# A change to a kernel

A Trainium2 kernel in Tile for eight cores. Each change is traced through the code before it is run; then its result is given, and at the end why.

## The inputs

From the reference program:

~~~python
D_MODEL = 1024
BATCH = 1
SEQ = 512
DEPTH = 1
CHUNK = 64
HEAD_DIM = 64
HA_Q = 8
HA_KV = 2
HA_GROUP = HA_Q // HA_KV
WINDOW = 128
WIN_CHUNKS = WINDOW // CHUNK
HB = 8
B_PAST_CHUNKS = 8
B_BAND = (B_PAST_CHUNKS + 1) * CHUNK
REL_CLIP = 256
T5_BUCKETS = 32
T5_MAX_DIST = 128
N_GROUPS = 4
EXPERTS_PER_GROUP = 8
EXPERT_FF = 256
TOP_K = 2
EPS = 1e-6
NEG = -1e30
N_BRANCH = 2
A_Q = HA_Q * HEAD_DIM
A_KV = HA_KV * HEAD_DIM
B_W = HB * HEAD_DIM
IN_COLS = A_Q + 2 * A_KV + 3 * B_W
SPLITS = (A_Q, A_Q + A_KV, A_Q + 2 * A_KV, A_Q + 2 * A_KV + B_W, A_Q + 2 * A_KV + 2 * B_W)
kernel_name = "hybrid_chunk_causal_swa_sink_relpos_hier_moe"
_drawn_inputs = setup_float32
def setup_float32(seed: int = 0) -> dict:
    key = jax.random.key(0)
    ks = jax.random.split(key, 24)
    f32 = jnp.float32
    nrm = lambda k, shape, scale: jax.random.normal(k, shape, f32) * scale
    L, D = DEPTH, D_MODEL
    return {
        "x": nrm(ks[0], (BATCH, SEQ, D), 1.0),
        "t5_table": nrm(ks[1], (T5_BUCKETS, HA_Q), 0.5),
        "mix_norm_g": 1.0 + nrm(ks[2], (L, D), 0.05),
        "w_in": nrm(ks[3], (L, D, IN_COLS), D ** -0.5),
        "attn_sinks": nrm(ks[4], (L, HA_Q), 0.5),
        "relpos_table": nrm(ks[5], (L, 2 * REL_CLIP + 1, HB), 0.5),
        "w_branch_a": nrm(ks[6], (L, A_Q, D), A_Q ** -0.5),
        "w_branch_b": nrm(ks[7], (L, B_W, D), B_W ** -0.5),
        "w_gate": nrm(ks[8], (L, D, N_BRANCH * D), D ** -0.5),
        "b_gate": nrm(ks[9], (L, N_BRANCH * D), 0.1),
        "w_out": nrm(ks[10], (L, D, D), D ** -0.5),
        "ffn_norm_g": 1.0 + nrm(ks[11], (L, D), 0.05),
        "w_router_group": nrm(ks[12], (L, D, N_GROUPS), D ** -0.5),
        "b_router_group": nrm(ks[13], (L, N_GROUPS), 0.01),
        "w_router_expert": nrm(ks[14], (L, D, N_GROUPS * EXPERTS_PER_GROUP), D ** -0.5),
        "b_router_expert": nrm(ks[15], (L, N_GROUPS * EXPERTS_PER_GROUP), 0.01),
        "w_expert_gate": nrm(ks[16], (L, N_GROUPS, EXPERTS_PER_GROUP, D, EXPERT_FF), D ** -0.5),
        "w_expert_up": nrm(ks[17], (L, N_GROUPS, EXPERTS_PER_GROUP, D, EXPERT_FF), D ** -0.5),
        "w_expert_down": nrm(ks[18], (L, N_GROUPS, EXPERTS_PER_GROUP, EXPERT_FF, D), EXPERT_FF ** -0.5),
        "final_norm_g": 1.0 + nrm(ks[19], (D,), 0.05),
    }
def setup_float32(seed=0):
    import zlib
    import numpy as np
    out = dict(_drawn_inputs(seed))
    spreads = {}
    factors = {'attn_sinks': 8.0, 'b_gate': 2.931, 'b_router_group': 10.859, 'b_router_expert': 3.198}
    for name, (base, spread) in spreads.items():
        noise = np.random.default_rng([zlib.crc32(name.encode()), seed]).standard_normal(out[name].shape)
        drawn = base * np.exp(spread * noise) if base else spread * noise
        out[name] = __import__('jax').numpy.asarray(drawn.astype(out[name].dtype))
    for name, factor in factors.items():
        out[name] = (out[name] * factor).astype(out[name].dtype)
    return out
def setup_inputs():
    return {k: jnp.asarray(v).astype(jnp.bfloat16) for k, v in setup_float32(0).items()}
~~~

## The kernel

This version passes the check below. Parts that the changes do not touch are left out, as marked.

~~~python
import numpy as np
import ml_dtypes
from concourse import bass, mybir
from concourse.libnrt import PhysicalAddress, logical_to_physical_core_id
from concourse.replica_groups import get_dma_mask_from_physical
BF = mybir.dt.bfloat16
F32 = mybir.dt.float32
I32 = mybir.dt.int32
G = [list(range(8))]
A8 = ("core_a", "core_b", "hbm")
ACT = mybir.ActivationFunctionType
ALU = mybir.AluOpType
AX = mybir.AxisListType
NEG = -1e30
EPS = 1e-6
CAP = 64
BIG = 2.0 ** 60
def input_shard_spec():
    return {
        "t5_table": (None, A8),
        "attn_sinks": (None, A8),
        "relpos_table": (None, None, A8),
        "w_gate": (None, None, A8),
        "b_gate": (None, A8),
    }
def t5_bucket(rel):
    n, ret = abs(rel), 16 if rel > 0 else 0
    return ret + (n if n < 8 else 8 + sum(n >= e for e in (12, 16, 23, 32, 46, 64, 91)))
def host_consts():
    hot = np.zeros((32, 384))
    for j in range(384):
        hot[t5_bucket(127 - j), j] = 1.0
    ident = np.eye(128)
    return [a.astype(ml_dtypes.bfloat16) for a in (np.concatenate([ident, ident[::-1]], axis=1), hot)]
def kernel(tc, ins, outs):
    nc = tc.nc
    out = outs[0]
    x = ins["x"]
    E = mybir.EngineType
    Sync, NoSync = mybir.DependencyClass.Sync, mybir.DependencyClass.NoSync
    with tc.sbuf_pool(name="sb", bufs=1) as pool, tc.psum_pool(name="ps", bufs=1) as pp:
        def sb(name, shape, dt=BF, tag=None, bufs=1):
            return pool.tile(list(shape), dt, name=name, tag=tag or name, bufs=bufs)
        def bank(name="m"):
            return pp.tile([128, 512], F32, name="m_" + name, tag="m", bufs=5)
        def obank(name):
            return pp.tile([128, 512], F32, name="o_" + name, tag="o", bufs=1)
        def tbank(name="t"):
            return pp.tile([128, 1024], BF, name="t_" + name, tag="t", bufs=2)
        def after(d, trig, why, cls=Sync):
            tc.add_manual_dep(d.ins, trig.ins.name, mybir.DependencyInfo(cls, mybir.DependencyReason.DATA), reason=why)
# ... lines 52 to 55 left out
        OG = [sb("OG%d" % i, [128, 8, 256]) for i in range(2)]
        shared = [gAll[:], oAll[:], Hall[0][:], mall[:], wall[:], Hall[1][:]] + [r[:] for r in recv] + [o[:] for o in OG] + [fall[:]]
        with tc.manual_schedule(engines={E.SP, E.PE, E.Activation, E.DVE, E.Pool}), \
# ... lines 59 to 61 left out
            def send(i, dst, src, **kw):
                inc[i] = cc.remote_dma_broadcast_einops(dst, src, remote_sem=sem[i], **kw)
                return cc.last_trigger
            def receive(i):
                cc.wait_inc(sem[i], inc[i], acquire=[shared[i]])
            def exchange(i, dst, src, **kw):
                t = send(i, dst, src, **kw)
                receive(i)
                return t
            c1, chot = host_consts()
            c1d, hotd = nc.inline_tensor(c1, name="kc1"), nc.inline_tensor(chot, name="khot")
            tiny = sb("tiny", [128, 2], F32)
            nc.vector.memset(tiny[:], 0.0)
            nc.scalar.activation(tiny[:, 1:2], tiny[:, 0:1], ACT.Exp)
            hot, t5, cI = sb("hot", [32, 384]), sb("t5", [32, 1]), sb("cI", [128, 256])
            nc.scalar.dma_start(out=hot[:], in_=hotd[:, :])
            nc.scalar.dma_start(out=t5[:], in_=ins["t5_table"][:, :])
            nc.scalar.dma_start(out=cI[:], in_=c1d[:, :])
            ident, flip = cI[:, 0:128], cI[:, 128:256]
            tab = ins["relpos_table"]
            ext = tc.dram_tile([768], BF, name="ext")
            nc.scalar.dma_start(out=ext[0:513], in_=tab[0, :, 0])
            xs = sb("xs", [128, 4, 1024], tag="big0")
            xv = x[0].rearrange("(t p) d -> p t d", p=128)
            for t in range(4):
                nc.sync.dma_start(out=xs[:, t, :], in_=xv[:, t, :])
            pid = nc.sync.partition_id()
            wq = sb("wq", [128, 8, 6, 64])
            w_in = ins["w_in"][0].rearrange("(k p) n -> p k n", p=128)
            r64 = pid * 64
            g64 = (pid // 4) * 64
            offs = (r64, r64 + 768, g64 + 512, r64 + 1280, g64 + 640, r64 + 1792)
            for i in (2, 3, 0, 1, 4, 5):
                off = offs[i]
                nc.sync.dma_start(out=wq[:, :, i, :], in_=w_in[:, :, bass.ds(off, 64)])
            wg = sb("wg", [128, 8, 256])
            smr = sb("smr", [18, 128])
            nc.gpsimd.dma_start(out=smr[0:8, :], in_=ins["mix_norm_g"][0].rearrange("(k p) -> k p", p=128))
            nc.gpsimd.dma_start(out=smr[16:18, :], in_=ins["b_gate"][0].rearrange("(k p) -> k p", p=128))
            nc.gpsimd.dma_start(out=smr[8:16, :], in_=ins["ffn_norm_g"][0].rearrange("(k p) -> k p", p=128))
            nc.gpsimd.dma_start(out=ext[513:768].unsqueeze(1), in_=tab[0, 512:513, :].broadcast_to([255, 1]))
            sinkr, row0 = sb("sinkr", [128, 1]), sb("row0", [128, 128])
            nc.gpsimd.memset(sinkr[:], 0.0)
            nc.gpsimd.dma_start(out=sinkr[0:1, :], in_=ins["attn_sinks"][:, :])
            nc.gpsimd.memset(row0[:], 0.0)
            nc.gpsimd.memset(row0[0:1, :], 1.0)
            mhalf = sb("mhalf", [128, 1], F32)
            nc.gpsimd.memset(mhalf[:], -0.5)
            warm = sb("warm", [128, 512])
            nc.vector.memset(warm[:], 0.0)
            def heat(n):
                wps = obank("warm")
                for _ in range(n):
                    nc.tensor.matmul(wps[:], lhsT=warm[:, 0:128], rhs=warm[:], start=True, stop=True)
            ss, rr = sb("ss", [128, 4], F32), sb("rr", [128, 4], F32)
            hn = sb("hn", [128, 4, 1024], tag="big1")
            hT = sb("hT", [128, 8, 512], tag="big2")
            junk, junkv = sb("junk", [128, 1024]), sb("junkv", [128, 1024], tag="gt", bufs=2)
            gT = sb("gT", [128, 18], F32)
            def square(t):
                if t:
                    nc.scalar.activation(junk[:], xs[:, t, :], ACT.Square, scale=1.0 / 32, accum_out=ss[:, t:t + 1])
                else:
                    nc.vector.scalar_tensor_tensor(junkv[:], xs[:, t, :], 1.0 / 1024, xs[:, t, :], op0=ALU.mult, op1=ALU.mult,
                                                   accum_out=ss[:, t:t + 1])
            def rstd(t):
                nc.gpsimd.tensor_scalar(rr[:, t:t + 1], ss[:, t:t + 1], EPS, None, op0=ALU.add)
                nc.gpsimd.tensor_tensor(rr[:, t:t + 1], rr[:, t:t + 1], mhalf[:], op=ALU.pow)
            heat(7)
            vps = bank("va")
            nc.tensor.matmul(vps[0:1, 0:384], lhsT=t5[:], rhs=hot[:], start=True, stop=True)
            square(0)
            rstd(0)
            va = sb("va", [1, 384])
            nc.vector.tensor_copy(va[:], vps[0:1, 0:384])
            vext = tc.dram_tile([384], BF, name="vext")
            nc.gpsimd.dma_start(out=vext[:].unsqueeze(0), in_=va[:])
            square(1)
            rstd(1)
            square(2)
            rstd(2)
            heat(2)
            smp = tbank("sm")
            nc.tensor.transpose(smp[:, 0:18], smr[:], ident[0:18, 0:18])
            nc.vector.tensor_copy(gT[:], smp[:, 0:18])
            square(3)
            rstd(3)
            TB, TA = sb("TB", [128, 512]), sb("TA", [128, 256])
            eap, vap = ext[:], vext[:]
            nc.sync.dma_start(out=TB[:], in_=bass.AP(tensor=eap.tensor, offset=eap.offset + 129, ap=[[1, 128], [1, 512]]))
            nc.sync.dma_start(out=TA[:], in_=bass.AP(tensor=vap.tensor, offset=vap.offset, ap=[[1, 128], [1, 256]]))
            nc.sync.dma_start(out=wg[:], in_=ins["w_gate"][0].rearrange("(k p) n -> p k n", p=128))
            hbg = sb("hbg", [128, 2], F32)
            nc.gpsimd.tensor_scalar(hbg[:], gT[:, 16:18], 0.5, None, op0=ALU.mult)
            nc.gpsimd.memset(TB[0:64, 0:64], NEG)
            nc.gpsimd.memset(TA[0:64, 0:64], NEG)
            nc.gpsimd.memset(TA[64:128, 128:256], NEG)
            nc.gpsimd.memset(TA[0:64, 192:256], NEG)
            identF, pair0 = sb("identF", [128, 128], F32), sb("pair", [128, 2, 64], F32)
            nc.gpsimd.tensor_copy(identF[:], ident)
            nc.gpsimd.tensor_tensor(pair0[:, 0], ident[:, 0:64], ident[:, 64:128], op=ALU.add)
            nc.gpsimd.tensor_scalar(pair0[:, 1], pair0[:, 0], 1.0 / 1024, None, op0=ALU.mult)
            nc.gpsimd.tensor_copy(pair0[:, 0], pair0[:, 1])
            quad, e256 = sb("quad", [128, 4, 32], F32), sb("e256", [128, 1], F32)
            for q in range(4):
                nc.gpsimd.tensor_tensor(quad[:, q], pair0[:, 0, 0:32], pair0[:, 0, 32:64], op=ALU.add)
            nc.gpsimd.memset(e256[:], EPS * 256)
            quad = quad[:].rearrange("p a b -> p (a b)")
            pair, identF = pair0[:].rearrange("p a b -> p (a b)"), identF[:]
            ones, tri, dup = sb("ones", [64, 128]), sb("tri", [64, 2, 64]), sb("dup", [64, 2, 64])
            iota = sb("iota", [128, 64, 4])
            nc.gpsimd.memset(ones[:], 1.0)
            for i in range(2):
                nc.gpsimd.affine_select(out=tri[:, i, :], in_=ones[:, 0:64], pattern=[[1, 64]], compare_op=ALU.is_ge, fill=0.0,
                                        base=0, channel_multiplier=-1)
                nc.gpsimd.tensor_scalar(dup[:, i, :], ident[0:64, 0:64], 1024.0, None, op0=ALU.mult)
            nc.gpsimd.iota(iota[:], pattern=[[1, 64], [0, 4]], base=1, channel_multiplier=0, allow_small_or_imprecise_dtypes=True)
            tri, dup, ones = tri[:].rearrange("p a b -> p (a b)"), dup[:].rearrange("p a b -> p (a b)"), ones[:]
            wab = sb("wab", [128, 8, 1024])
            d = nc.sync.dma_start(out=wab[0:64], in_=ins["w_branch_a"][0].rearrange("(r p) n -> p r n", p=64))
            nc.sync.dma_start(out=wab[64:128], in_=ins["w_branch_b"][0].rearrange("(r p) n -> p r n", p=64))
            wo = sb("wo", [128, 8, 1024])
            wov = ins["w_out"][0].rearrange("(k p) n -> p k n", p=128)
            xres, gg = sb("xres", [128, 512]), sb("gg", [128, 256])
            wre, wrg, rb = sb("wre", [128, 8, 32]), sb("wrg", [128, 8, 4]), sb("rb", [64, 36])
            for h in range(2):
                hs = slice(h * 64, h * 64 + 64)
                c = slice(h * 512, h * 512 + 512)
                nc.sync.dma_start(out=xres[hs, :], in_=x[0, bass.ds(pid * 64, 64), c])
            nc.sync.dma_start(out=wrg[:], in_=ins["w_router_group"][0].rearrange("(p k) n -> p k n", k=8))
            nc.sync.dma_start(out=wre[:], in_=ins["w_router_expert"][0].rearrange("(p k) n -> p k n", k=8))
            nc.sync.dma_start(out=rb[:, 0:4], in_=ins["b_router_group"][:, :].broadcast_to([64, 4]))
            nc.sync.dma_start(out=rb[:, 4:36], in_=ins["b_router_expert"][:, :].broadcast_to([64, 32]))
            nc.sync.dma_start(out=wo[:, 0:4], in_=wov[:, 0:4])
            wge, wue, wde = sb("wge", [128, 8, 4, 256]), sb("wue", [128, 8, 4, 256]), sb("wde", [128, 2, 4, 1024])
            def wload(name, e):
                dst = {"w_expert_gate": wge, "w_expert_up": wue, "w_expert_down": wde}[name]
                src = ins[name][0].rearrange("g e (k p) n -> (g e) p k n", p=128)
                return nc.sync.dma_start(out=dst[:, :, e, :], in_=src[bass.ds(pid * 4 + e, 1)].squeeze(0))
            wload("w_expert_gate", 0)
            nc.sync.dma_start(out=wo[:, 4:6], in_=wov[:, 4:6])
            for q in range(4):
                nc.sync.dma_start(out=gg[q * 32:q * 32 + 32, :],
                                  in_=ins["final_norm_g"][q * 256:q * 256 + 256].unsqueeze(0).broadcast_to([32, 256]))
            wr = sb("wr", [128, 8, 36])
            nc.gpsimd.tensor_scalar(wr[:, :, 0:4], wrg[:], BIG, None, op0=ALU.mult)
            nc.gpsimd.tensor_scalar(rb[:, 0:4], rb[:, 0:4], BIG, None, op0=ALU.mult)
            nc.gpsimd.tensor_copy(wr[:, :, 4:36], wre[:])
            gap = gT[:, 0:8].unsqueeze(2).broadcast_to([128, 8, 128])
            tps = {}
            def norm_a(t):
                nc.vector.tensor_scalar(hn[:, t, :], xs[:, t, :], rr[:, t:t + 1], None, op0=ALU.mult)
                ta = pp.tile([128, 1024], BF, name="xa", tag="m", bufs=5)
                tb = pp.tile([128, 1024], BF, name="xb", tag="m", bufs=5)
                tps[t] = (ta, tb)
                for k in range(8):
                    o = ta[:, k * 128:(k + 1) * 128] if k < 3 else tb[:, (k - 3) * 128:(k - 2) * 128]
                    nc.tensor.transpose(o, hn[:, t, k * 128:(k + 1) * 128], ident)
            def norm_b(t):
                cols = slice(t * 128, t * 128 + 128)
                ta, tb = tps[t]
                for k in range(3):
                    nc.scalar.activation(hT[:, k, cols], ta[:, k * 128:(k + 1) * 128], ACT.Copy, scale=gT[:, k:k + 1])
                nc.vector.tensor_tensor(hT[:, 3:, cols], tb[:, 0:640].rearrange("p (k n) -> p k n", n=128), gap[:, 3:, :], op=ALU.mult)
            qT, kT, vv = sb("qT", [128, 512]), sb("kT", [128, 512]), sb("vv", [128, 4, 128])
            pk = {}
            def kproj(t):
                if t % 2 == 0:
                    pk[0] = bank("k")
                o = pk[0][:, (t % 2) * 128:(t % 2) * 128 + 128]
                for k in range(8):
                    nc.tensor.matmul(o, lhsT=wq[:, k, 2:4, :], rhs=hT[:, k, t * 128:t * 128 + 128], start=k == 0, stop=k == 7)
                if t % 2:
                    nc.scalar.activation(kT[:, (t - 1) * 128:(t + 1) * 128], pk[0][:, 0:256], ACT.Copy)
            def qproj(t0, n):
                p = bank("q")
                cols = slice(t0 * 128, (t0 + n) * 128)
                for k in range(8):
                    nc.tensor.matmul(p[:, 0:n * 128], lhsT=wq[:, k, 0:2, :], rhs=hT[:, k, cols], start=k == 0, stop=k == 7)
                nc.scalar.activation(qT[:, cols], p[:, 0:n * 128], ACT.Copy, scale=0.125)
            def vproj(t0, n):
                p = pp.tile([128, 512], F32, name="v", tag="t", bufs=2)
                for t in range(t0, t0 + n):
                    o = p[:, (t - t0) * 128:(t - t0 + 1) * 128]
                    for k in range(8):
                        nc.tensor.matmul(o, lhsT=hT[:, k, t * 128:t * 128 + 128], rhs=wq[:, k, 4:6, :], start=k == 0, stop=k == 7)
                nc.vector.tensor_copy(vv[:, t0:t0 + n, :].rearrange("p a d -> p (a d)"), p[:, 0:n * 128])
            oT = sb("oT", [128, 512])
            nm, den, rec = sb("nm", [128, 4, 2], F32), sb("den", [128, 4, 2], F32), sb("rec", [128, 4, 2], F32)
            st = {}
            def scores(t):
                nb, na, t0 = (t + 1) * 128, (256 if t else 128), max(t - 1, 0)
                cols = slice(t * 128, t * 128 + 128)
                sA, sB = bank("sA"), bank("sB")
                nc.tensor.matmul(sA[:, 0:na], lhsT=qT[0:64, cols], rhs=kT[0:64, t0 * 128:nb], start=True, stop=False)
                nc.tensor.matmul(sB[:, 0:nb], lhsT=qT[64:128, cols], rhs=kT[64:128, 0:nb], start=True, stop=False)
                if t:
                    nc.tensor.matmul(sA[:, 0:128], lhsT=TA[:, 128:256], rhs=flip, start=False, stop=False)
                nc.tensor.matmul(sA[:, na - 128:na], lhsT=TA[:, 0:128], rhs=flip, start=False, stop=True)
                nc.tensor.matmul(sA[:, na:na + 1], lhsT=row0[:], rhs=sinkr[:], start=True, stop=True)
                for j in range(t + 1):
                    dl = (t - j) * 128
                    nc.tensor.matmul(sB[:, j * 128:(j + 1) * 128], lhsT=TB[:, dl:dl + 128], rhs=flip, start=False, stop=j == t)
                st[t] = (sA, sB, na, nb, t0)
            def rowmax(t):
                sA, sB, na, nb, t0 = st[t]
                nc.vector.tensor_reduce(nm[:, t, 0:1], sA[:, 0:na + 1], axis=AX.X, op=ALU.max, negate=True)
                nc.vector.tensor_reduce(nm[:, t, 1:2], sB[:, 0:nb], axis=AX.X, op=ALU.max, negate=True)
            def expo(t):
                sA, sB, na, nb, t0 = st[t]
                PA = pool.tile([128, 258], BF, name="PA", tag="PA", bufs=4)
                PB = pool.tile([128, 512], BF, name="PB", tag="PB", bufs=4)
                nc.scalar.activation(PA[:, 0:na + 1], sA[:, 0:na + 1], ACT.Exp, bias=nm[:, t, 0:1], accum_out=den[:, t, 0:1])
                nc.scalar.activation(PB[:, 0:nb], sB[:, 0:nb], ACT.Exp, bias=nm[:, t, 1:2], accum_out=den[:, t, 1:2])
                st[t] = st[t] + (PA, PB)
            def probs_t(t):
                sA, sB, na, nb, t0, PA, PB = st[t]
                n = (na + nb) // 128
                tp = tbank("P")
                for j in range(n):
                    src = PA[:, j * 128:(j + 1) * 128] if j * 128 < na else PB[:, j * 128 - na:(j + 1) * 128 - na]
                    nc.tensor.transpose(tp[:, j * 128:(j + 1) * 128], src, ident)
                PT = pool.tile([128, 768], BF, name="PT", tag="PT", bufs=3)
                nc.vector.tensor_copy(PT[:, 0:n * 128], tp[:, 0:n * 128])
                nc.vector.reciprocal(rec[:, t, :], den[:, t, :])
                st[t] = st[t] + (PT,)
            Ob = {}
            def pv(t):
                sA, sB, na, nb, t0, PA, PB, PT = st[t]
                if not Ob:
                    Ob[0] = obank("O")
                O = Ob[0][:, t * 128:t * 128 + 128]
                for j in range(na // 128):
                    nc.tensor.matmul(O[:, 0:64], lhsT=PT[:, j * 128:(j + 1) * 128], rhs=vv[:, t0 + j, 0:64],
                                     start=j == 0, stop=j == na // 128 - 1)
                for j in range(t + 1):
                    nc.tensor.matmul(O[:, 64:128], lhsT=PT[:, na + j * 128:na + (j + 1) * 128], rhs=vv[:, j, 64:128],
                                     start=j == 0, stop=j == t)
                osb = pool.tile([128, 128], BF, name="osb", tag="osb", bufs=4)
                nc.vector.tensor_tensor(osb[:].rearrange("p (a d) -> p a d", a=2), O.rearrange("p (a d) -> p a d", a=2),
                                        rec[:, t, :].unsqueeze(2).broadcast_to([128, 2, 64]), op=ALU.mult)
                st[t] = st[t] + (osb,)
            def o_t(ts):
                tp = tbank("o")
                for t in ts:
                    nc.tensor.transpose(tp[:, t * 128:t * 128 + 128], st[t][-1][:], ident)
                cols = slice(min(ts) * 128, max(ts) * 128 + 128)
                return nc.scalar.activation(oT[:, cols], tp[:, cols], ACT.Copy)
            gate = sb("gate", [128, 2, 512])
            gps = {}
            def gmm(b, ks):
                if b not in gps:
                    gps[b] = bank("g")
                for k in ks:
                    nc.tensor.matmul(gps[b][:], lhsT=wg[:, k, b * 128:(b + 1) * 128], rhs=hT[:, k, :], start=k == 0, stop=k == 7)
            def gact(b):
                gt = pool.tile([128, 512], BF, name="gt", tag="gt", bufs=2)
                nc.scalar.activation(gt[:], gps[b][:], ACT.Tanh, bias=hbg[:, b:b + 1], scale=0.5)
                return nc.vector.tensor_scalar(gate[:, b, :], gt[:], 0.5, 0.5, op0=ALU.mult, op1=ALU.add)
            norm_a(0)
            heat(2)
            norm_a(1)
            norm_b(0)
            heat(1)
            kproj(0)
            norm_a(2)
            norm_b(1)
            kproj(1)
            norm_a(3)
            norm_b(2)
            kproj(2)
            norm_b(3)
            kproj(3)
            qproj(3, 1)
            vproj(3, 1)
            scores(3)
            rowmax(3)
            qproj(2, 1)
            expo(3)
            vproj(2, 1)
            scores(2)
            rowmax(2)
            qproj(0, 2)
            expo(2)
            probs_t(3)
            scores(1)
            scores(0)
# ... lines 349 to 370 left out
            exchange(0, gAll[:].rearrange("p (R b) f -> p R b f", R=8), gate[:].rearrange("p b (S f) -> p b S f", S=8),
                     rearrange="R p b S f -> S p R b f")
            d = nc.sync.dma_start(out=wo[:, 6:8], in_=wov[:, 6:8])
            after(d, last_o, "with E1")
            d = wload("w_expert_up", 0)
# ... lines 376 to 379 left out
            WT, wrf = sb("WT", [36, 128, 8]), sb("wrf", [128, 8, 36], F32)
            wtp = tbank("wt")
            for k in range(8):
                nc.tensor.transpose(wtp[0:36, k * 128:(k + 1) * 128], wr[:, k, :], ident)
            nc.vector.tensor_copy(WT[:].rearrange("n p k -> n k p"), wtp[0:36, :].rearrange("n (k p) -> n k p", k=8))
            def router_weights():
                wtf = WT[:].rearrange("n p k -> n (p k)")
                wtq = tbank("wq")
                for k in range(8):
                    nc.tensor.transpose(wtq[:, k * 36:(k + 1) * 36], wtf[:, k * 128:(k + 1) * 128], ident[0:36, 0:36])
                nc.vector.tensor_tensor(wrf[:], wtq[:, 0:288].rearrange("p (k n) -> p k n", k=8),
                                        gT[:, 8:16].unsqueeze(2).broadcast_to([128, 8, 36]), op=ALU.mult)
            heat(1)
            ys = sb("ys", [128, 2, 512])
            mA, mB, mg = sb("mA", [128, 512]), sb("mB", [128, 512]), sb("mg", [128, 512])
            gf = gAll[:].rearrange("p a f -> p (a f)")
            for q in range(2):
                ya, yb = bank("ya"), bank("yb")
                for i in range(4):
                    nbk = q * 4 + i
                    for r in range(8):
                        for lo, y in ((0, ya), (64, yb)):
                            nc.tensor.matmul(y[:, i * 64:(i + 1) * 64], lhsT=wab[lo:lo + 64, r, nbk * 128:(nbk + 1) * 128],
                                             rhs=oAll[lo:lo + 64, r, :], start=r == 0, stop=r == 7)
                c = slice(q * 256, q * 256 + 256)
                nc.scalar.activation(ys[:, 0, c], ya[:, 0:256], ACT.Copy)
                nc.scalar.activation(ys[:, 1, c], yb[:, 0:256], ACT.Copy)
                if q == 0:
                    router_weights()
            for q in range(2):
                c = slice(q * 256, q * 256 + 256)
                nc.vector.tensor_tensor(mA[:, c], ys[:, 0, c], gf[:, c], op=ALU.mult)
                nc.vector.tensor_tensor(mB[:, c], ys[:, 1, c], gf[:, 512 + q * 256:512 + q * 256 + 256], op=ALU.mult)
                nc.vector.tensor_tensor(mg[:, c], mA[:, c], mB[:, c], op=ALU.add)
            xp = bank("xp")
            for k in range(8):
                for h in range(2):
                    nc.tensor.matmul(xp[h * 64:h * 64 + 64, :], lhsT=mg[:, k * 64:(k + 1) * 64], rhs=wo[:, k, h * 512:(h + 1) * 512],
                                     start=k == 0, stop=k == 7)
            heat(2)
            x2 = sb("x2", [128, 512], F32)
            for q in range(2):
                c = slice(q * 256, q * 256 + 256)
                nc.vector.tensor_tensor(x2[:, c], xp[:, c], xres[:, c], op=ALU.add)
            for i in range(2):
# ... lines 425 to 428 left out
            for q in range(2):
                c = slice(q * 256, q * 256 + 256)
                xt_ps = bank("x2T")
                for j in range(2):
                    nc.tensor.transpose(xt_ps[:, j * 128:(j + 1) * 128], x2[:, (q * 2 + j) * 128:(q * 2 + j + 1) * 128], identF)
                nc.scalar.activation(junk[:, c], x2[:, c], ACT.Square, accum_out=sq[:, q:q + 1])
                nc.vector.tensor_copy(x2T[:, q * 2:q * 2 + 2, :].rearrange("p a f -> p (a f)"), xt_ps[:, 0:256])
            lgp, r2p = bank("lg"), bank("r2")
            r2, ms2 = sb("r2", [128, 1], F32), sb("ms2", [128, 1], F32)
            def lgmm(j, first, last):
                for h in range(2):
                    nc.tensor.matmul(lgp[0:64, 0:36], lhsT=x2T[:, j, h * 64:h * 64 + 64], rhs=wrf[:, h * 4 + j, :],
                                     start=first and h == 0, stop=last and h == 1)
# ... lines 442 to 448 left out
            hb = sb("hb", [128, 512])
            nc.scalar.activation(hb[:, 0:256], x2[:, 0:256], ACT.Copy, scale=r2[:])
            exchange(2, Hall[0][:], hb[:, 0:256], repeat="R p f -> S p R f")
            nc.scalar.activation(hb[:, 256:512], x2[:, 256:512], ACT.Copy, scale=r2[:])
            H = slice(0, 64)
            lg = sb("lg", [64, 36], F32)
            nc.vector.scalar_tensor_tensor(lg[:], lgp[H, 0:36], r2[H], rb[:], op0=ALU.mult, op1=ALU.add)
            ngm = sb("ngm", [64, 2], F32)
            nc.vector.tensor_reduce(ngm[:, 0:1], lg[:, 0:4], axis=AX.X, op=ALU.max, negate=True)
            em = sb("em", [64, 32], F32)
            nc.vector.scalar_tensor_tensor(em[:].rearrange("p (g e) -> p g e", g=4), lg[:, 0:4].unsqueeze(2).broadcast_to([64, 4, 8]),
                                           ngm[:, 0:1], lg[:, 4:36].rearrange("p (g e) -> p g e", g=4), op0=ALU.add, op1=ALU.add)
            v8 = sb("v8", [64, 8], F32)
            nc.vector.max(v8[:], em[:])
            mmine, wmine = sb("mmine", [64, 32]), sb("wmine", [64, 32])
            mm = nc.vector.tensor_scalar(mmine[:], em[:], v8[:, 1:2], None, op0=ALU.is_ge)
            exchange(3, mall[:], mmine[:].rearrange("p (S e) -> p S e", S=8), rearrange="R p S e -> S p R e")
            exchange(5, Hall[1][:], hb[:, 256:512], repeat="R p f -> S p R f")
# ... lines 467 to 471 left out
            nv1 = sb("nv1", [64, 1], F32)
            nc.vector.tensor_scalar(nv1[:], v8[:, 0:1], -1.0, None, op0=ALU.mult)
            ge, zg = sb("ge", [64, 4], F32), sb("zg", [64, 1], F32)
            nc.vector.tensor_scalar(ngm[:, 1:2], ngm[:, 0:1], 1.0 / BIG, None, op0=ALU.mult)
            nc.scalar.activation(ge[:], lg[:, 0:4], ACT.Exp, bias=ngm[:, 1:2], scale=1.0 / BIG, accum_out=zg[:])
            ex = sb("ex", [64, 32], F32)
            nc.scalar.activation(ex[:], em[:], ACT.Exp, bias=nv1[:])
            wx, s2 = sb("wx", [64, 32], F32), sb("s2", [64, 1], F32)
            nc.vector.scalar_tensor_tensor(wx[:], em[:], v8[:, 1:2], ex[:], op0=ALU.is_ge, op1=ALU.mult, accum_out=s2[:])
            zz = sb("zz", [64, 1], F32)
            nc.vector.tensor_tensor(zz[:], s2[:], zg[:], op=ALU.mult)
            nc.vector.reciprocal(zz[:], zz[:])
            nc.vector.tensor_scalar(wmine[:], wx[:], zz[:], 0.5, op0=ALU.mult, op1=ALU.mult)
            exchange(4, wall[:], wmine[:].rearrange("p (S e) -> p S e", S=8), rearrange="R p S e -> S p R e")
            heat(9)
# ... lines 487 to 500 left out
            XT = sb("XT", [128, 8, 4, 64], tag="big0")
# ... lines 502 to 523 left out
            def sel_t():
                tpS = tbank("S")
                for pr in range(2):
                    for r in range(8):
                        c0 = (pr * 8 + r) * 64
                        for e2 in range(2):
                            nc.tensor.transpose(tpS[e2 * 64:e2 * 64 + 64, c0:c0 + 64], SelW[:, r, :, pr * 2 + e2], ident[0:64, 0:64])
                nc.scalar.activation(SelT[:].rearrange("p a r f -> p (a r f)"), tpS[:], ACT.Copy)
            hsl = sb("hsl", [128, 4, 2, 64])
            for e in range(4):
# ... lines 534 to 541 left out
                th = pool.tile([128, 128], F32, name="th", tag="th", bufs=2)
                nc.scalar.activation(th[:], pgu[:, 0:128], ACT.Tanh, scale=0.5)
                sg = pool.tile([128, 128], F32, name="sg", tag="sg", bufs=2)
                nc.vector.scalar_tensor_tensor(sg[:], th[:], 1.0, pgu[:, 0:128], op0=ALU.add, op1=ALU.mult)
                nc.vector.tensor_tensor(hsl[:, e].rearrange("p f c -> p (f c)"), sg[:], pgu[:, 128:256], op=ALU.mult)
            Y = sb("Y", [128, 2, 2, 512], tag="big2")
            def down(pr, pc):
                yp = bank("y") if pr else pp.tile([128, 512], F32, name="y", tag="t", bufs=2)
# ... lines 550 to 562 left out
            def comb(cp, u, s, pr):
                for i in range(2):
                    for c4 in range(4):
                        nc.tensor.matmul(cp[c4 * 32:c4 * 32 + 32, i * 256:i * 256 + 256], lhsT=SelT[:, pr, s + i, u * 32:u * 32 + 32],
                                         rhs=Y[:, pr, c4 // 2, (c4 % 2) * 256:(c4 % 2) * 256 + 256], start=pr == 0 and i == 0,
                                         stop=pr == 1 and i == 1, tile_position=(0, c4 * 32))
# ... lines 569 to 593 left out
            with tc.If(fv > 0):
# ... lines 595 to 605 left out
                with tc.For_i(0, 32) as e:
# ... lines 607 to 615 left out
                    th = pool.tile([128, 128], F32, name="th", tag="th", bufs=2)
                    nc.scalar.activation(th[:], pgu[:, 0:128], ACT.Tanh, scale=0.5)
                    sg = pool.tile([128, 128], F32, name="sg", tag="sg", bufs=2)
                    nc.vector.scalar_tensor_tensor(sg[:], th[:], 1.0, pgu[:, 0:128], op0=ALU.add, op1=ALU.mult)
                    nc.vector.tensor_tensor(hsl[:, 0].rearrange("p f c -> p (f c)"), sg[:], pgu[:, 128:256], op=ALU.mult)
                    yp = pp.tile([128, 512], F32, name="y", tag="t", bufs=2)
# ... lines 622 to 660 left out
~~~

## The check

Each version is built for the chip and then run in the instruction-level simulator with its race detector on. The run must end, and the outputs must be finite and agree with the reference within bounds. A version can fail by a data race, a semaphore race, a deadlock, NaN or inf, wrong values, a read of memory that it has not written, or a refusal by the build. The simulator fills memory that was never written with NaN and refuses most reads of bytes that still belong to an earlier tile. Tile gives a tile its slot at its first write; tiles of one tag take their slots in the order in which the code first writes them, while other ready work may be reordered; a deadlock over slots is found when the kernel is built.

## Change 1, to the kernel above

~~~diff
--- before.py
+++ after.py
@@ -74,16 +74,19 @@
             nc.vector.memset(tiny[:], 0.0)
             nc.scalar.activation(tiny[:, 1:2], tiny[:, 0:1], ACT.Exp)
             hot, t5, cI = sb("hot", [32, 384]), sb("t5", [32, 1]), sb("cI", [128, 256])
+            smr, smr2 = sb("smr", [8, 128]), sb("smr2", [10, 128])
             nc.scalar.dma_start(out=hot[:], in_=hotd[:, :])
             nc.scalar.dma_start(out=t5[:], in_=ins["t5_table"][:, :])
-            nc.scalar.dma_start(out=cI[:], in_=c1d[:, :])
-            ident, flip = cI[:, 0:128], cI[:, 128:256]
             tab = ins["relpos_table"]
             ext = tc.dram_tile([768], BF, name="ext")
             nc.scalar.dma_start(out=ext[0:513], in_=tab[0, :, 0])
             xs = sb("xs", [128, 4, 1024], tag="big0")
             xv = x[0].rearrange("(t p) d -> p t d", p=128)
-            for t in range(4):
+            nc.sync.dma_start(out=xs[:, 0, :], in_=xv[:, 0, :])
+            nc.sync.dma_start(out=cI[:], in_=c1d[:, :])
+            nc.sync.dma_start(out=smr[:], in_=ins["mix_norm_g"][0].rearrange("(k p) -> k p", p=128))
+            ident, flip = cI[:, 0:128], cI[:, 128:256]
+            for t in range(1, 4):
                 nc.sync.dma_start(out=xs[:, t, :], in_=xv[:, t, :])
             pid = nc.sync.partition_id()
             wq = sb("wq", [128, 8, 6, 64])
@@ -91,18 +94,14 @@
             r64 = pid * 64
             g64 = (pid // 4) * 64
             offs = (r64, r64 + 768, g64 + 512, r64 + 1280, g64 + 640, r64 + 1792)
-            for i in (2, 3, 0, 1, 4, 5):
-                off = offs[i]
-                nc.sync.dma_start(out=wq[:, :, i, :], in_=w_in[:, :, bass.ds(off, 64)])
+            def wqload(i):
+                nc.sync.dma_start(out=wq[:, :, i, :], in_=w_in[:, :, bass.ds(offs[i], 64)])
+            for i in (2, 3, 0, 1):
+                wqload(i)
             wg = sb("wg", [128, 8, 256])
-            smr = sb("smr", [18, 128])
-            nc.gpsimd.dma_start(out=smr[0:8, :], in_=ins["mix_norm_g"][0].rearrange("(k p) -> k p", p=128))
-            nc.gpsimd.dma_start(out=smr[16:18, :], in_=ins["b_gate"][0].rearrange("(k p) -> k p", p=128))
-            nc.gpsimd.dma_start(out=smr[8:16, :], in_=ins["ffn_norm_g"][0].rearrange("(k p) -> k p", p=128))
             nc.gpsimd.dma_start(out=ext[513:768].unsqueeze(1), in_=tab[0, 512:513, :].broadcast_to([255, 1]))
             sinkr, row0 = sb("sinkr", [128, 1]), sb("row0", [128, 128])
             nc.gpsimd.memset(sinkr[:], 0.0)
-            nc.gpsimd.dma_start(out=sinkr[0:1, :], in_=ins["attn_sinks"][:, :])
             nc.gpsimd.memset(row0[:], 0.0)
             nc.gpsimd.memset(row0[0:1, :], 1.0)
             mhalf = sb("mhalf", [128, 1], F32)
@@ -114,45 +113,71 @@
                 for _ in range(n):
                     nc.tensor.matmul(wps[:], lhsT=warm[:, 0:128], rhs=warm[:], start=True, stop=True)
             ss, rr = sb("ss", [128, 4], F32), sb("rr", [128, 4], F32)
-            hn = sb("hn", [128, 4, 1024], tag="big1")
             hT = sb("hT", [128, 8, 512], tag="big2")
-            junk, junkv = sb("junk", [128, 1024]), sb("junkv", [128, 1024], tag="gt", bufs=2)
+            junk = sb("junk", [128, 1024])
             gT = sb("gT", [128, 18], F32)
             def square(t):
-                if t:
-                    nc.scalar.activation(junk[:], xs[:, t, :], ACT.Square, scale=1.0 / 32, accum_out=ss[:, t:t + 1])
-                else:
-                    nc.vector.scalar_tensor_tensor(junkv[:], xs[:, t, :], 1.0 / 1024, xs[:, t, :], op0=ALU.mult, op1=ALU.mult,
-                                                   accum_out=ss[:, t:t + 1])
+                nc.scalar.activation(junk[:], xs[:, t, :], ACT.Square, scale=1.0 / 32, accum_out=ss[:, t:t + 1])
             def rstd(t):
                 nc.gpsimd.tensor_scalar(rr[:, t:t + 1], ss[:, t:t + 1], EPS, None, op0=ALU.add)
                 nc.gpsimd.tensor_tensor(rr[:, t:t + 1], rr[:, t:t + 1], mhalf[:], op=ALU.pow)
-            heat(7)
+                nc.gpsimd.tensor_copy(rh[:, 0, t:t + 1], rr[:, t:t + 1])
+                nc.gpsimd.tensor_tensor(rh[:, 1, t:t + 1], rr[:, t:t + 1], rh[:, 0, t:t + 1], op=ALU.subtract)
+            rh = sb("rh", [128, 2, 4])
+            heat(5)
+            smp = tbank("sm")
+            nc.tensor.transpose(smp[:, 0:8], smr[:], ident[0:8, 0:8])
+            nc.vector.tensor_copy(gT[:, 0:8], smp[:, 0:8])
+            gap = gT[:, 0:8].unsqueeze(2).broadcast_to([128, 8, 128])
+            tps = {}
+            def norm_a(t):
+                na = 2 if t < 2 else 0
+                tb = pp.tile([128, 1024], BF, name="xb", tag="m", bufs=5)
+                ta = pp.tile([128, 1024], BF, name="xa", tag="m", bufs=5) if na else None
+                tps[t] = (ta, tb, na)
+                for k in range(8):
+                    o = ta[:, k * 128:(k + 1) * 128] if k < na else tb[:, (k - na) * 128:(k - na + 1) * 128]
+                    nc.tensor.transpose(o, xs[:, t, k * 128:(k + 1) * 128], ident)
+            def norm_b(t):
+                cols = slice(t * 128, t * 128 + 128)
+                ta, tb, na = tps[t]
+                for k in range(na):
+                    nc.scalar.activation(hT[:, k, cols], ta[:, k * 128:(k + 1) * 128], ACT.Copy, scale=gT[:, k:k + 1])
+                nc.vector.tensor_tensor(hT[:, na:, cols], tb[:, 0:(8 - na) * 128].rearrange("p (k n) -> p k n", n=128), gap[:, na:, :], op=ALU.mult)
+            square(0)
+            rstd(0)
+            norm_a(0)
+            norm_b(0)
             vps = bank("va")
             nc.tensor.matmul(vps[0:1, 0:384], lhsT=t5[:], rhs=hot[:], start=True, stop=True)
-            square(0)
-            rstd(0)
+            norm_a(1)
+            square(1)
+            norm_b(1)
             va = sb("va", [1, 384])
             nc.vector.tensor_copy(va[:], vps[0:1, 0:384])
             vext = tc.dram_tile([384], BF, name="vext")
             nc.gpsimd.dma_start(out=vext[:].unsqueeze(0), in_=va[:])
-            square(1)
             rstd(1)
+            norm_a(2)
             square(2)
+            norm_b(2)
             rstd(2)
             heat(2)
-            smp = tbank("sm")
-            nc.tensor.transpose(smp[:, 0:18], smr[:], ident[0:18, 0:18])
-            nc.vector.tensor_copy(gT[:], smp[:, 0:18])
+            norm_a(3)
             square(3)
+            norm_b(3)
             rstd(3)
+            nc.gpsimd.dma_start(out=smr2[8:10, :], in_=ins["b_gate"][0].rearrange("(k p) -> k p", p=128))
+            nc.gpsimd.dma_start(out=smr2[0:8, :], in_=ins["ffn_norm_g"][0].rearrange("(k p) -> k p", p=128))
+            nc.gpsimd.dma_start(out=sinkr[0:1, :], in_=ins["attn_sinks"][:, :])
             TB, TA = sb("TB", [128, 512]), sb("TA", [128, 256])
             eap, vap = ext[:], vext[:]
             nc.sync.dma_start(out=TB[:], in_=bass.AP(tensor=eap.tensor, offset=eap.offset + 129, ap=[[1, 128], [1, 512]]))
+            wqload(4)
             nc.sync.dma_start(out=TA[:], in_=bass.AP(tensor=vap.tensor, offset=vap.offset, ap=[[1, 128], [1, 256]]))
+            wqload(5)
             nc.sync.dma_start(out=wg[:], in_=ins["w_gate"][0].rearrange("(k p) n -> p k n", p=128))
             hbg = sb("hbg", [128, 2], F32)
-            nc.gpsimd.tensor_scalar(hbg[:], gT[:, 16:18], 0.5, None, op0=ALU.mult)
             nc.gpsimd.memset(TB[0:64, 0:64], NEG)
             nc.gpsimd.memset(TA[0:64, 0:64], NEG)
             nc.gpsimd.memset(TA[64:128, 128:256], NEG)
@@ -162,6 +187,7 @@
             nc.gpsimd.tensor_tensor(pair0[:, 0], ident[:, 0:64], ident[:, 64:128], op=ALU.add)
             nc.gpsimd.tensor_scalar(pair0[:, 1], pair0[:, 0], 1.0 / 1024, None, op0=ALU.mult)
             nc.gpsimd.tensor_copy(pair0[:, 0], pair0[:, 1])
+            nc.gpsimd.tensor_scalar(hbg[:], gT[:, 16:18], 0.5, None, op0=ALU.mult)
             quad, e256 = sb("quad", [128, 4, 32], F32), sb("e256", [128, 1], F32)
             for q in range(4):
                 nc.gpsimd.tensor_tensor(quad[:, q], pair0[:, 0, 0:32], pair0[:, 0, 32:64], op=ALU.add)
@@ -207,45 +233,43 @@
             nc.gpsimd.tensor_scalar(wr[:, :, 0:4], wrg[:], BIG, None, op0=ALU.mult)
             nc.gpsimd.tensor_scalar(rb[:, 0:4], rb[:, 0:4], BIG, None, op0=ALU.mult)
             nc.gpsimd.tensor_copy(wr[:, :, 4:36], wre[:])
-            gap = gT[:, 0:8].unsqueeze(2).broadcast_to([128, 8, 128])
-            tps = {}
-            def norm_a(t):
-                nc.vector.tensor_scalar(hn[:, t, :], xs[:, t, :], rr[:, t:t + 1], None, op0=ALU.mult)
-                ta = pp.tile([128, 1024], BF, name="xa", tag="m", bufs=5)
-                tb = pp.tile([128, 1024], BF, name="xb", tag="m", bufs=5)
-                tps[t] = (ta, tb)
-                for k in range(8):
-                    o = ta[:, k * 128:(k + 1) * 128] if k < 3 else tb[:, (k - 3) * 128:(k - 2) * 128]
-                    nc.tensor.transpose(o, hn[:, t, k * 128:(k + 1) * 128], ident)
-            def norm_b(t):
-                cols = slice(t * 128, t * 128 + 128)
-                ta, tb = tps[t]
-                for k in range(3):
-                    nc.scalar.activation(hT[:, k, cols], ta[:, k * 128:(k + 1) * 128], ACT.Copy, scale=gT[:, k:k + 1])
-                nc.vector.tensor_tensor(hT[:, 3:, cols], tb[:, 0:640].rearrange("p (k n) -> p k n", n=128), gap[:, 3:, :], op=ALU.mult)
+            Rs = sb("Rs", [128, 512], F32)
+            def spread():
+                p = bank("R")
+                for t in range(4):
+                    for i in range(2):
+                        nc.tensor.matmul(p[:, t * 128:t * 128 + 128], lhsT=rh[:, i, t:t + 1].broadcast_to([128, 128]), rhs=ident,
+                                         start=i == 0, stop=i == 1)
+                nc.scalar.activation(Rs[:], p[:], ACT.Copy)
+            def small_t():
+                p = tbank("sm2")
+                nc.tensor.transpose(p[:, 0:10], smr2[:], ident[0:10, 0:10])
+                nc.vector.tensor_copy(gT[:, 8:18], p[:, 0:10])
             qT, kT, vv = sb("qT", [128, 512]), sb("kT", [128, 512]), sb("vv", [128, 4, 128])
             pk = {}
             def kproj(t):
                 if t % 2 == 0:
-                    pk[0] = bank("k")
-                o = pk[0][:, (t % 2) * 128:(t % 2) * 128 + 128]
+                    pk[t] = bank("k")
+                o = pk[t - t % 2][:, (t % 2) * 128:(t % 2) * 128 + 128]
                 for k in range(8):
                     nc.tensor.matmul(o, lhsT=wq[:, k, 2:4, :], rhs=hT[:, k, t * 128:t * 128 + 128], start=k == 0, stop=k == 7)
-                if t % 2:
-                    nc.scalar.activation(kT[:, (t - 1) * 128:(t + 1) * 128], pk[0][:, 0:256], ACT.Copy)
+            def kout(t):
+                c = slice(t * 128, t * 128 + 256)
+                nc.vector.tensor_tensor(kT[:, c], pk[t][:, 0:256], Rs[:, c], op=ALU.mult)
             def qproj(t0, n):
                 p = bank("q")
                 cols = slice(t0 * 128, (t0 + n) * 128)
                 for k in range(8):
                     nc.tensor.matmul(p[:, 0:n * 128], lhsT=wq[:, k, 0:2, :], rhs=hT[:, k, cols], start=k == 0, stop=k == 7)
-                nc.scalar.activation(qT[:, cols], p[:, 0:n * 128], ACT.Copy, scale=0.125)
+                nc.vector.scalar_tensor_tensor(qT[:, cols], p[:, 0:n * 128], 0.125, Rs[:, cols], op0=ALU.mult, op1=ALU.mult)
             def vproj(t0, n):
                 p = pp.tile([128, 512], F32, name="v", tag="t", bufs=2)
                 for t in range(t0, t0 + n):
                     o = p[:, (t - t0) * 128:(t - t0 + 1) * 128]
                     for k in range(8):
                         nc.tensor.matmul(o, lhsT=hT[:, k, t * 128:t * 128 + 128], rhs=wq[:, k, 4:6, :], start=k == 0, stop=k == 7)
-                nc.vector.tensor_copy(vv[:, t0:t0 + n, :].rearrange("p a d -> p (a d)"), p[:, 0:n * 128])
+                for t in range(t0, t0 + n):
+                    nc.scalar.activation(vv[:, t, :], p[:, (t - t0) * 128:(t - t0 + 1) * 128], ACT.Copy, scale=rr[:, t:t + 1])
             oT = sb("oT", [128, 512])
             nm, den, rec = sb("nm", [128, 4, 2], F32), sb("den", [128, 4, 2], F32), sb("rec", [128, 4, 2], F32)
             st = {}
@@ -316,23 +340,19 @@
                     nc.tensor.matmul(gps[b][:], lhsT=wg[:, k, b * 128:(b + 1) * 128], rhs=hT[:, k, :], start=k == 0, stop=k == 7)
             def gact(b):
                 gt = pool.tile([128, 512], BF, name="gt", tag="gt", bufs=2)
-                nc.scalar.activation(gt[:], gps[b][:], ACT.Tanh, bias=hbg[:, b:b + 1], scale=0.5)
+                gr = pool.tile([128, 512], F32, name="gr", tag="gr", bufs=1)
+                nc.vector.tensor_tensor(gr[:], gps[b][:], Rs[:], op=ALU.mult)
+                nc.scalar.activation(gt[:], gr[:], ACT.Tanh, bias=hbg[:, b:b + 1], scale=0.5)
                 return nc.vector.tensor_scalar(gate[:, b, :], gt[:], 0.5, 0.5, op0=ALU.mult, op1=ALU.add)
-            norm_a(0)
-            heat(2)
-            norm_a(1)
-            norm_b(0)
-            heat(1)
             kproj(0)
-            norm_a(2)
-            norm_b(1)
             kproj(1)
-            norm_a(3)
-            norm_b(2)
             kproj(2)
-            norm_b(3)
             kproj(3)
+            spread()
             qproj(3, 1)
+            kout(0)
+            kout(2)
+            small_t()
             vproj(3, 1)
             scores(3)
             rowmax(3)
~~~

### Trace

1. The hunks in order.
- Hunk 1: `smr` shrinks to [8,128] and `smr2` [10,128] is new. The loads of `cI` and `smr` move to the sync queue, behind `xs[:, 0, :]`.
- Hunk 2: `wqload(i)` is introduced and slices 4 and 5 are deferred. The three gpsimd loads into `smr` and the load of `sinkr` leave this place.
- Hunk 3: `hn` (tag big1) and `junkv` (tag gt) go. `rh` [128,2,4] BF is new. `norm_a`/`norm_b` move up and transpose raw `xs`. The transpose of `smr` now fills `gT[:, 0:8]` only. Loads of `smr2` and `sinkr` follow `rstd(3)`. The `hbg` line is removed.
- Hunk 4: the `hbg` line returns, after the `pair0` lines.
- Hunk 5: `Rs`, `spread()`, `small_t()` and `kout()` are new. `kproj`, `qproj` and `vproj` change their evacuation.
- Hunk 6: `gact` gains `gr`. The call sequence changes; `spread()` and `small_t()` are called after the kproj calls.

2. `smr` and `cI`. Writers are `nc.sync.dma_start(out=cI[:], ...)` and `nc.sync.dma_start(out=smr[:], ...)`, and both precede the first read, `transpose(smp[:, 0:8], smr[:], ident[0:8, 0:8])`. The input has 8 partitions and 128 columns, so the output is 128 by 8. `ident` is bound before its users. Closed by those two loads.

3. Does `rstd` use `rh` before it exists? The function body names `rh`, and `rh = sb("rh", [128, 2, 4])` runs before the first call `rstd(0)`. The Pool order is rr, then copy to `rh[:,0]`, then the subtraction into `rh[:,1]`, all in SBUF on the same partitions. High part plus rounding residue represent rr to about 16 bits. Closed.

4. PSUM slots of tag m, five buffers, by first write. In `norm_a(0)` k=0 writes `ta`, so ta0, tb0, va, ta1, tb1 fill the five. The later tiles tb2, tb3, k0, k2, R, q(3), and sA and sB of `scores(3)` each take a slot that an earlier tile has released: ta0's is released by the ScalarE copies of `norm_b(0)`, tb0's by the VectorE multiply of `norm_b(0)`, va's by `tensor_copy(va[:], ...)`, and k0's by `kout(0)`, which is written before `scores(3)`. No wait points forward in these lines. Each bank holds [128,1024] BF = 2048 bytes, and eight transposes use all 1024 columns when `na` is 0; the slices end at 8*128. Closed.

5. Is `hT` complete for every k? For t=0 and 1, `na`=2: ScalarE writes k=0 and 1, VectorE writes `hT[:, 2:, cols]` with 6*128 = 768 columns of `tb`. For t=2 and 3, `na`=0: VectorE writes all 8 with 1024 columns, and `ta` is None but never touched. `gap` reads `gT[:, 0:8]`, written by `tensor_copy(gT[:, 0:8], smp[:, 0:8])` before it. Closed.

6. The scale of a row now has to arrive later. In `spread`, lhsT is `rh[:, i, t:t+1]` broadcast to 128 columns and rhs is `ident`, so out[m,n] = rh[n,i,t]. Two matmuls per t add high and residue. The `start` of t=1 clears the bank's written bits, but by the Trainium skill's PSUM page it clears bits and not data, and the t=0 group is already finished. `Rs[:, t*128+n]` is thus rr of token n in tile t. `kout` multiplies columns 0:256 for t=0 and 256:512 for t=2, which are the columns of `pk[0]` and `pk[2]`. `qproj` uses `Rs[:, cols]` times 0.125. `vproj` has tokens on partitions and uses `scale=rr[:, t:t + 1]`. Each of these VectorE instructions has one PSUM input and one SBUF input, which is legal. Closed.

7. `wqload(4)` and `wqload(5)` are written before `vproj(3, 1)` reads `wq[:, k, 4:6, :]`. `TB` and `TA` are still loaded before the Pool memsets. `sinkr` gets its memset first and its DMA later, and it is read in `scores`. Closed.

8. Who writes `gT[:, 16:18]` before `hbg` reads it? Originally `tensor_copy(gT[:], smp[:, 0:18])` wrote all 18 columns, then `tensor_scalar(hbg[:], gT[:, 16:18], 0.5, ...)` read them. Now the early copy writes columns 0:8. The remaining writer is `nc.vector.tensor_copy(gT[:, 8:18], p[:, 0:10])` inside `small_t`.

9. The position of the call decides. `hbg` is issued right after `tensor_copy(pair0[:, 0], pair0[:, 1])`, outside any function. `small_t()` is called after `kout(2)`, far below, and even its definition stands below the `hbg` line. No earlier call exists. Dependencies are taken from the trace as written, so the `hbg` read has no writer to wait for; the later copy is held behind the read instead. No schedule delivers the b_gate values: the 128 by 2 elements of `gT[:, 16:18]` are unwritten at the read.

10. Could another tile have put harmless bytes there? `gT` has its own tag with one buffer, and only columns 0:8 have been written. The simulator fills never-written memory with NaN. `hbg` would then be NaN on every partition and be used as `bias=hbg[:, b:b + 1]` in the Tanh of `gact`, so the gate would be NaN too. The first event is the read itself.

11. The rest of `small_t`: `smr2` rows 0:8 are ffn_norm_g and rows 8:10 are b_gate, so the transposed columns land at 8:16 and 16:18. `router_weights` reads `gT[:, 8:16]` after this call. Those columns are in order; only `hbg` is early.

12. `gact`: `gr` is [128,512] F32, read by the Tanh after the VectorE multiply, one buffer reused for the second b under a write-after-read wait. The `gact` calls are left out; the body writes `gr` before reading it. Closed.

13. Weighing. Slots, scales and the deferred row factor hold up. The certain fault is `tensor_scalar(hbg[:], gT[:, 16:18], ...)`, ahead of the sole writer of those columns on every schedule. The forecast is a failure by a read of never-written memory; NaN in the gate would be its consequence.

Verdict before the run: it reads memory that it has not written, or goes out of bounds (chance of passing: 3 in 100).

### Result

The version read memory that it had not written, or went out of bounds.

~~~text
concourse.bass_interp.WorkerFailure: Worker process crashed during simulation: 1 (exit code 1), 2 (exit code 1), 3 (exit code 1), 4 (exit code 1), 5 (exit code 1), 6 (exit code 1), 7 (exit code 1), 8 (exit code 1)
Worker 1 raised RuntimeError: Attempt to read data for sbuf tensor gT_159 (id: 34) accessed memory that's uninitialized
(The other workers' errors are in this exception's `raised`, and on stderr.)
~~~

## Why change 1 failed

Another version passed the same check. Against the failing version:

~~~diff
--- before.py
+++ after.py
@@ -187,7 +187,6 @@
             nc.gpsimd.tensor_tensor(pair0[:, 0], ident[:, 0:64], ident[:, 64:128], op=ALU.add)
             nc.gpsimd.tensor_scalar(pair0[:, 1], pair0[:, 0], 1.0 / 1024, None, op0=ALU.mult)
             nc.gpsimd.tensor_copy(pair0[:, 0], pair0[:, 1])
-            nc.gpsimd.tensor_scalar(hbg[:], gT[:, 16:18], 0.5, None, op0=ALU.mult)
             quad, e256 = sb("quad", [128, 4, 32], F32), sb("e256", [128, 1], F32)
             for q in range(4):
                 nc.gpsimd.tensor_tensor(quad[:, q], pair0[:, 0, 0:32], pair0[:, 0, 32:64], op=ALU.add)
@@ -245,6 +244,7 @@
                 p = tbank("sm2")
                 nc.tensor.transpose(p[:, 0:10], smr2[:], ident[0:10, 0:10])
                 nc.vector.tensor_copy(gT[:, 8:18], p[:, 0:10])
+                nc.gpsimd.tensor_scalar(hbg[:], gT[:, 16:18], 0.5, None, op0=ALU.mult)
             qT, kT, vv = sb("qT", [128, 512]), sb("kT", [128, 512]), sb("vv", [128, 4, 128])
             pk = {}
             def kproj(t):
~~~

The message names `gT`. The early copy, `nc.vector.tensor_copy(gT[:, 0:8], smp[:, 0:8])`, fills 8 of its 18 columns. Columns 8 to 17 come only from `nc.vector.tensor_copy(gT[:, 8:18], p[:, 0:10])` inside `small_t`, called after `kout(2)`. `nc.gpsimd.tensor_scalar(hbg[:], gT[:, 16:18], 0.5, ...)` stands far earlier in the trace, so no writer precedes it and no wait can be derived. The message gives neither columns nor instruction. The other printed reads of `gT` touch columns 0:8 after their copy or 8:16 after `small_t`, so this is the read.

The deciding rule comes from the code order together with the stated check: a read depends on writes traced before it, and a read of never-written bytes like this one by `tensor_scalar` is refused. In the passing kernel the `hbg` line followed `tensor_copy(gT[:], smp[:, 0:18])`, which wrote all 18 columns.

Hunk 1 of the repair deletes the early read. Hunk 2 issues it right after the copy of columns 8:18, so Pool waits for VectorE. That cures the order and hides nothing.

A chip would be harmed as well (not run): Pool would read whatever SBUF held, and the Tanh in `gact` would take that as bias in place of half of `b_gate`.

The trace in hindsight. Steps 8 and 9 decided it: the copy of columns 0:8 leaves 16:18 to `small_t`, whose call stands below the `hbg` read. The message, naming `gT` as uninitialized, confirms step 10's claim that the read itself comes first, before any NaN reaches the gate. The passing version keeps the slot order, `rh`, `Rs`, `kout` and `gr` of steps 3 to 6 and 12 unchanged, so those doubts are settled for the simulator only. Step 12 rested partly on left-out `gact` calls and said so. The trace named no second fault.

To carry over. When one copy that fills a whole tile is split into an early and a late part, list every reader by column range and check that each stands, in traced call order, after the part that writes its columns; a writer inside a function counts from its call.
